# A change to a kernel

A Trainium2 kernel in Tile. Each change is traced through the code before it is run; then its result is given, and at the end why.

## The inputs

From the reference program:

~~~python
D_MODEL = 1024
BATCH = 1
SEQ = 256
DEPTH = 2
MEM_LEN = 256
DA_HEADS = 8
DA_HEAD_DIM = 64
DA_V_DIM = 2 * DA_HEAD_DIM
DA_WIDTH = DA_HEADS * DA_V_DIM
QK_WIDTH = DA_HEADS * 2 * DA_HEAD_DIM
LAMBDA_INIT_SCALE = 0.1
CONV_WIDTH = 512
CONV_K = 3
MEM_HEADS = 4
MEM_HEAD_DIM = 128
MEM_WIDTH = MEM_HEADS * MEM_HEAD_DIM
N_BRANCH = 3
ROPE_THETA = 10000.0
Q_BLOCK = 128
N_EXPERTS = 16
N_GROUPS = 4
EXPERTS_PER_GROUP = N_EXPERTS // N_GROUPS
TOP_K = 2
D_FF_EXPERT = 512
EXPERT_BLOCK = 128
LN_EPS = 1e-5
RMS_EPS = 1e-5
DEEPNORM_ALPHA = (2 * DEPTH) ** 0.25
DEEPNORM_BETA = (8 * DEPTH) ** -0.25
IN_SIZES = (QK_WIDTH, QK_WIDTH, DA_WIDTH, CONV_WIDTH, CONV_WIDTH, CONV_WIDTH, MEM_WIDTH, N_BRANCH * D_MODEL)
IN_COLS = sum(IN_SIZES)
IN_SPLITS = tuple(sum(IN_SIZES[:i + 1]) for i in range(len(IN_SIZES) - 1))
kernel_name = 'hybrid_diffattn_shortconv_memxattn_grouped_moe'
~~~

The reference program's inputs, by name, type and shape:

~~~text
x: float32 [1, 256, 1024]
mem: float32 [1, 256, 1024]
positions: int32 [1, 256]
w_in: float32 [2, 1024, 8192]
lambda_q1: float32 [2, 64]
lambda_k1: float32 [2, 64]
lambda_q2: float32 [2, 64]
lambda_k2: float32 [2, 64]
diff_subln_g: float32 [2, 128]
conv_w: float32 [2, 3, 512]
w_mem_kv: float32 [2, 1024, 1024]
w_br_attn: float32 [2, 1024, 1024]
w_br_conv: float32 [2, 512, 1024]
w_br_mem: float32 [2, 512, 1024]
w_out: float32 [2, 1024, 1024]
ln1_g: float32 [2, 1024]
ln1_b: float32 [2, 1024]
ln2_g: float32 [2, 1024]
ln2_b: float32 [2, 1024]
w_router: float32 [1024, 16]
router_bias: float32 [16]
w_exp_gate: float32 [2, 16, 1024, 512]
w_exp_up: float32 [2, 16, 1024, 512]
w_exp_down: float32 [2, 16, 512, 1024]
~~~

## The kernel

This version passes the check below. Parts that the changes do not touch are left out, as marked.

~~~python
import math
from contextlib import ExitStack, nullcontext
import numpy as np
import concourse.bass as bass
import concourse.tile as tile
from concourse import mybir
from concourse.bass import ds
from concourse._compat import with_exitstack
F32 = mybir.dt.float32
F32R = mybir.dt.float32r
BF = mybir.dt.bfloat16
I32 = mybir.dt.int32
AF = mybir.ActivationFunctionType
OP = mybir.AluOpType
AX = mybir.AxisListType
PE = mybir.EngineType.PE
D = 1024
S = 256
DEPTH = 2
H = 8
KD = D // 128
E = 16
EG = 4
CAP = 64
FF = 512
ALPHA = (2 * DEPTH) ** 0.25
EPS = 1e-5
NEG = -1.0e30
LAM = [0.8 - 0.6 * math.exp(-0.3 * l) for l in range(DEPTH)]
TWO_PI = 2.0 * math.pi
C1 = 6.28125
C2 = float(np.float32(math.floor((TWO_PI - C1) * 2 ** 20) / 2 ** 20))
C3 = float(np.float32(TWO_PI - C1 - C2))
MAGIC = 12582912.0
REV = (0, 0, 0, 0)
WARM = 0
EARLY = 0
NU = 5
GDVE = ()
BETWEEN = 3
AHEAD = 8
MORE = 3
STEADY = 9
HL_BUFS = 6
S_BUFS = 12
X_BUFS = 3
L_BUFS = 15
@with_exitstack
def trunk(ctx: ExitStack, tc: tile.TileContext, x, mem, positions, w_in, lq1, lk1, lq2, lk2, subln, conv_w,
          w_kv, w_ba, w_bc, w_bm, w_out, ln1_g, ln1_b, ln2_g, ln2_b, w_router, r_bias, w_eg, w_eu, w_ed,
          cst, out):
    nc = tc.nc
    const = ctx.enter_context(tc.tile_pool(name="const", bufs=1))
    sb = ctx.enter_context(tc.tile_pool(name="sb", bufs=1))
    ps = ctx.enter_context(tc.tile_pool(name="ps", bufs=1, space=bass.MemoryType.PSUM))
    ctx.enter_context(tc.manual_schedule(engines={PE}))
    def bank(shape, tag="g", dtype=F32):
        return ps.tile(shape, dtype, name="ps_" + tag, tag=tag, bufs=4)
    def big(shape, dtype, name):
        return sb.tile(shape, dtype, name=name, tag="L", bufs=L_BUFS)
    def small(shape, dtype, name):
        return sb.tile(shape, dtype, name=name, tag="S", bufs=S_BUFS)
    def other(shape, dtype, name):
        return sb.tile(shape, dtype, name=name, tag="X", bufs=X_BUFS)
    def row_bcast(src, n):
        return bass.AP(tensor=src.tensor, offset=src.offset, ap=[[0, 128], [1, n]])
    def ws(w, c0):
        return [((slice(0, 8),), w[:, c0:c0 + 256].rearrange("(k p) n -> p k n", p=128))], (8, 256)
    def mv(w, r0, c0):
        return [((slice(0, 4),), w[r0:r0 + 512, c0:c0 + 512].rearrange("(k p) n -> p k n", p=128))], (4, 512)
    def rows(w, r0):
        return [((slice(0, 2),), w[r0:r0 + 256, :].rearrange("(k p) n -> p k n", p=128))], (2, 1024)
    plan = []
    def plan_mem(l):
        plan.extend([ws(w_kv[l], 0), ws(w_kv[l], 256), mv(w_kv[l], 0, 512), mv(w_kv[l], 512, 512)])
    for l in range(DEPTH):
        wi = w_in[l]
        plan_mem(l)
        for p in range(4):
            plan += [ws(wi, p * 256), ws(wi, 1024 + p * 256)]
            if p % 2 == 0:
                c = 2048 + (p // 2) * 512
                plan += [mv(wi, 0, c), mv(wi, 512, c)]
        plan += [ws(wi, 4608), ws(wi, 4864)]
        for j in range(2):
            plan += [ws(wi, 4096 + j * 256), ws(wi, 3584 + j * 256), ws(wi, 3072 + j * 256)]
        for j in range(4):
            c = j * 256
            plan += [ws(wi, 5120 + i * 1024 + c) for i in range(3)]
            if 0 < j < 3:
                plan.append(rows(w_out[l], c - 256))
            plan.append(ws(w_ba[l], c))
            plan.append(([((slice(0, 4),), w_bc[l][:, c:c + 256].rearrange("(k p) n -> p k n", p=128)),
                          ((slice(4, 8),), w_bm[l][:, c:c + 256].rearrange("(k p) n -> p k n", p=128))],
                         (8, 256)))
        plan += [mv(w_eg[l][0], 0, 0)] if EARLY else []
        plan += [rows(w_out[l], 512), rows(w_out[l], 768)]
        plan += [] if EARLY else [mv(w_eg[l][0], 0, 0)]
        plan += [mv(w_eg[l][0], 512, 0)]
        for e in range(E):
            plan += [mv(w_eu[l][e], 0, 0), mv(w_eu[l][e], 512, 0)]
            if e + 1 < E:
                plan += [mv(w_eg[l][e + 1], 0, 0), mv(w_eg[l][e + 1], 512, 0)]
            plan += [mv(w_ed[l][e], 0, 0), mv(w_ed[l][e], 0, 512)]
    raws = {}
    state = {"fetched": 0, "taken": 0, "ahead": AHEAD}
    def fetch():
        i = state["fetched"]
        if i >= len(plan):
            return
        state["fetched"] = i + 1
        parts, (a, b) = plan[i]
        t = sb.tile([128, a, b], F32, name="raw", tag="L", bufs=L_BUFS)
        for (sl,), src in parts:
            nc.sync.dma_start(t[:, sl, :], src)
        raws[i] = t
    def ahead(n=None):
        if n is not None:
            state["ahead"] = n
        while state["fetched"] < min(len(plan), state["taken"] + state["ahead"]):
            fetch()
    def after(ins):
        return tc.issue_after(ins.ins) if ins is not None else nullcontext()
    def take(plain=False):
        i = state["taken"]
        state["taken"] = i + 1
        raw = raws.pop(i)
        a, b = plan[i][1]
        res = []
        for h in range(2):
            if (a, b) == (8, 256):
                src, shape = raw[:, :, h * 128:(h + 1) * 128], [128, 8, 128]
            else:
                src, shape = raw[:, h * (a // 2):(h + 1) * (a // 2), :], [128, a // 2, b]
                if plain and h:
                    res.append(src)
                    continue
            hi = sb.tile(shape, F32R, name="hi", tag="hi", bufs=HL_BUFS)
            lo = sb.tile(shape, F32R, name="lo", tag="lo", bufs=HL_BUFS)
            with after(state.get("act")):
                nc.scalar.activation(hi, src, AF.Copy)
            with after(state.get("dve")):
                nc.vector.tensor_tensor(lo, src, hi.bitcast(F32), op=OP.subtract)
            res.append((hi, lo))
        ahead()
        return res
    def split(hi, lo, src, scale=None):
        if scale is None:
            return (nc.scalar.activation(hi, src, AF.Copy),
                    nc.vector.tensor_tensor(lo, src, hi.bitcast(F32), op=OP.subtract))
        nc.scalar.activation(hi, src, AF.Copy, scale=scale)
        nc.vector.scalar_tensor_tensor(lo, src, scale, hi.bitcast(F32), op0=OP.mult, op1=OP.subtract)
    mm = nc.tensor.matmul
    def ws_block(dst, w, act, k0=0, n=8):
        (wh, wl), (ah, al) = w, act
        for k in range(n):
            mm(dst, wh[:, k0 + k, :], ah[:, k, :], start=(k == 0), stop=False)
            mm(dst, wh[:, k0 + k, :], al[:, k, :], start=False, stop=False)
        for k in range(n):
            mm(dst, wl[:, k0 + k, :], ah[:, k, :], start=False, stop=(k == n - 1))
    ones = const.tile([128, 128], F32, name="ones")
    jp = const.tile([128, 128], I32, name="jp")
    nc.gpsimd.iota(jp, pattern=[[1, 128]], base=0, channel_multiplier=-1)
    mts = {}
    def load_mem(l, eng):
        mt = big([128, 2, D], F32, "mt")
        for t in range(2):
            eng.dma_start(mt[:, t, :], mem[0, t * 128:(t + 1) * 128, :])
        mts[l] = mt
# ... lines 170 to 172 left out
    xt = big([128, 2, D], F32, "xt")
# ... lines 174 to 178 left out
    cc = const.tile([128, 2], F32, name="cc")
# ... lines 180 to 186 left out
        src = a if n > 1 else bass.AP(tensor=a.tensor, offset=a.offset, ap=[[128, 1], [1, 128]])
# ... lines 188 to 191 left out
    rb = const.tile([128, E], F32, name="rb")
    nc.gpsimd.dma_start(rb, row_bcast(r_bias, E))
    i64 = const.tile([128, CAP], F32, name="i64")
    nc.gpsimd.iota(i64, pattern=[[1, CAP]], base=1, channel_multiplier=0, allow_small_or_imprecise_dtypes=True)
    dec16 = const.tile([128, E], F32, name="dec16")
    nc.gpsimd.iota(dec16, pattern=[[-1, E]], base=E, channel_multiplier=0, allow_small_or_imprecise_dtypes=True)
    ident = const.tile([128, 128], F32, name="ident")
    nc.vector.tensor_scalar(ident, jp, 0.0, None, op0=OP.is_equal)
    identb = const.tile([128, 128], BF, name="identb")
    nc.vector.tensor_copy(identb, ident)
    before = const.tile([128, 128], BF, name="before")
    nc.vector.tensor_scalar(before, jp, 0.0, None, op0=OP.is_gt)
    cmask = const.tile([128, 128], F32, name="cmask")
    nc.vector.tensor_scalar(cmask, jp, 0.0, NEG, op0=OP.is_gt, op1=OP.mult)
    onesb = const.tile([128, 128], BF, name="onesb")
    nc.vector.memset(onesb, 1.0)
    nc.gpsimd.memset(ones, 1.0)
    mhalf = const.tile([128, 4], F32, name="mhalf")
    nc.gpsimd.memset(mhalf, -0.5)
    cmask2 = cmask[:, None, :].to_broadcast([128, 2, 128])
    def transposed(src):
        th, tl = big([128, KD, S], F32R, "th"), big([128, KD, S], F32R, "tl")
        for k in range(0, KD, 2):
            b = bank([128, 2, S])
            for a in range(2):
                for t in range(2):
                    nc.tensor.transpose(b[:, a, t * 128:(t + 1) * 128],
                                        src[:, t, (k + a) * 128:(k + a + 1) * 128], ident)
            state["last"] = split(th[:, k:k + 2, :], tl[:, k:k + 2, :], b)
        return th, tl
    def gain_shift(g, b):
        gb = big([128, 2, D], F32, "gb")
        nc.gpsimd.dma_start(gb[:, 0, :], row_bcast(g, D))
        nc.gpsimd.dma_start(gb[:, 1, :], row_bcast(b, D))
        return gb
    def rsqrt(v):
        nc.gpsimd.tensor_scalar(v, v, EPS, None, op0=OP.add)
        nc.gpsimd.tensor_tensor(v, v, mhalf[:, 0:1], op=OP.pow)
    def residual(xt, acc, st, t):
        sm = sb.tile([128, 2], F32, name="rsum", bufs=2)
        nm, rstd = st[:, 0, t:t + 1], st[:, 1, t:t + 1]
        for c in range(2):
            v = xt[:, t, c * 512:(c + 1) * 512]
            nc.vector.scalar_tensor_tensor(v, v, ALPHA, acc[c], op0=OP.mult, op1=OP.add, accum_out=sm[:, c:c + 1])
        nc.vector.tensor_scalar(nm, sm[:, 0:1], sm[:, 1:2], -1.0 / D, op0=OP.add, op1=OP.mult)
        sq = small([128, D], BF, "sqx")
        nc.scalar.activation(sq, xt[:, t, :], AF.Square, bias=nm, accum_out=rstd)
        nc.gpsimd.tensor_scalar(rstd, rstd, 1.0 / D, EPS, op0=OP.mult, op1=OP.add)
        nc.gpsimd.tensor_tensor(rstd, rstd, mhalf[:, 0:1], op=OP.pow)
    def normalise(xt, st, gb, t):
        v = xt[:, t, :]
        nc.vector.scalar_tensor_tensor(v, v, st[:, 0, t:t + 1], gb[:, 0, :], op0=OP.add, op1=OP.mult)
        nc.vector.scalar_tensor_tensor(v, v, st[:, 1, t:t + 1], gb[:, 1, :], op0=OP.mult, op1=OP.add)
    def layer_norm(xt, accs, gb):
        st = sb.tile([128, 2, 2, 6], F32, name="st")
        mvt = sb.tile([128, 2, 2], F32, name="mvt")
        for t in range(2):
            for c in range(2):
                v = xt[:, t, c * 512:(c + 1) * 512]
                nc.vector.scalar_tensor_tensor(v, v, ALPHA, accs[t][c], op0=OP.mult, op1=OP.add)
                nc.vector.bn_stats(st[:, t, c, :], v)
            nc.vector.bn_aggr(mvt[:, t, :], st[:, t])
            rsqrt(mvt[:, t, 1:2])
        for t in range(2):
            v = xt[:, t, :]
            nc.vector.scalar_tensor_tensor(v, v, mvt[:, t, 0:1], gb[:, 0, :], op0=OP.subtract, op1=OP.mult)
            nc.vector.scalar_tensor_tensor(v, v, mvt[:, t, 1:2], gb[:, 1, :], op0=OP.mult, op1=OP.add)
    kv = {}
    def mem_units(l):
        act = mT.pop(l)
        km = [small([128, 2, S], F32, "km") for _ in range(2)]
        vm = [small([128, 512], F32, "vm") for _ in range(2)]
        kv[l] = km, vm
        for j in range(2):
            b = bank([128, 2, S])
            w = take()
            for i in range(2):
                ws_block(b[:, i, :], w[i], act)
                yield 2600
            nc.scalar.activation(km[j], b, AF.Copy)
        yield from mv_units(act, vm)
    def mv_units(act, dsts):
# ... lines 274 to 289 left out
    mT = {0: transposed(mts.pop(0))}
    state["act"], state["dve"] = state["last"]
    units = mem_units(0)
    for _ in range(NU):
        next(units)
    state["act"] = state["dve"] = None
    xT = transposed(xt)
    for _ in units:
# ... lines 298 to 303 left out
    for name, quarter in (("sin", 0.0), ("cos", 0.25)):
# ... lines 305 to 319 left out
        tab = const.tile([128, S], F32, name=name)
# ... lines 321 to 328 left out
    def columns():
        b = bank([128, 62])
        nc.tensor.transpose(b, prow, ident[0:62, 0:62])
        pcol = const.tile([128, 62], F32, name="pcol")
        nc.vector.tensor_copy(pcol, b)
        lpr = const.tile([128, 2], F32, name="lpr")
# ... lines 335 to 338 left out
        for l in range(DEPTH):
            wg, wb = const.tile([128, KD, E], F32, name=f"wr{l}"), small([128, KD, E], F32, "wb")
# ... lines 341 to 345 left out
        par["subs"] = const.tile([128, DEPTH], F32, name="subs")
# ... lines 347 to 349 left out
    def sums(lpr, wbs):
        lexp = const.tile([128, 2, DEPTH], F32, name="lexp")
# ... lines 352 to 355 left out
        nlam = par["nlam"] = const.tile([128, DEPTH], F32, name="nlam")
# ... lines 357 to 360 left out
        mm(b, ones, wbs, start=True, stop=True)
        wsum = par["wsum"] = const.tile([128, DEPTH, E], F32, name="wsum")
        nc.scalar.activation(wsum, b[:, 0], AF.Copy)
        bw = par["bw"] = const.tile([128, DEPTH, E], F32, name="bw")
        nc.vector.tensor_tensor(bw, b[:, 1], rb[:, None, :].to_broadcast([128, DEPTH, E]), op=OP.add)
    def proj(l, xT, qk, vt, br, late2):
        def one():
            b = bank([128, 2, S])
            w = take()
            for i in range(2):
                ws_block(b[:, i, :], w[i], xT)
                yield 2600
            return b
# ... lines 374 to 413 left out
    def softmax_parts(b, width, scale, n=2):
        st = sb.tile([128, 3, 2], F32, name="smm", bufs=4)
        nc.vector.tensor_reduce(st[:, 0, :n], b, axis=AX.X, op=OP.max)
        nc.vector.tensor_scalar(st[:, 0, :n], st[:, 0, :n], -scale, None, op0=OP.mult)
        p = small([128, n, width], F32, "p")
        for c in range(n):
            nc.scalar.activation(p[:, c, :], b[:, c, :], AF.Exp, scale=scale, bias=st[:, 0, c:c + 1],
                                 accum_out=st[:, 1, c:c + 1])
        nc.vector.reciprocal(st[:, 2, :n], st[:, 1, :n])
        return p, st[:, 2, :]
    def attention(l, p, qk, vt, yT, fill, values):
# ... lines 425 to 427 left out
        for h in range(2):
            st = sb.tile([128, 3, 2, 2], F32, name="sm", bufs=4)
# ... lines 430 to 477 left out
        ss = sb.tile([128, 2, 2], F32, name="ss", bufs=2)
# ... lines 479 to 485 left out
        on = small([128, 2, 2, 128], F32, "on")
# ... lines 487 to 526 left out
    def mixers(l, xT, done):
# ... lines 528 to 530 left out
        def late():
            yT.extend([big([128, KD, S], F32R, "yh"), big([128, KD, S], F32R, "yl")])
        def late2():
            if "c" in br:
                return
            ch, cl = big([128, KD, S], F32R, "ch"), big([128, KD, S], F32R, "cl")
            br["c"] = ch[:, 0:4, :], cl[:, 0:4, :]
            br["m"] = ch[:, 4:8, :], cl[:, 4:8, :]
        gen = proj(l, xT, qk, vt, br, late2)
        def fill(ns):
            while ns > 0:
                try:
                    ns -= next(gen)
                except StopIteration:
                    return
        def values(i):
            while (i, "v") not in qk:
                next(gen)
# ... lines 549 to 563 left out
        for _ in gen:
            pass
        acc = None
        def out_proj(j):
            nonlocal acc
            if acc is None:
                acc = [[bank([128, 512], "acc") for _ in range(2)] for _ in range(2)]
            js = j if isinstance(j, tuple) else (j,)
            steps = []
            for j in js:
                w = take()
                m = ms[j]
                steps += [(j, i, a, ww) for i in range(2)
                          for a, ww in ((m[0], w[i][0]), (m[1], w[i][0]), (m[0], w[i][1]))]
            n = len(steps)
            for g in (range(2),) if len(js) == 1 else ((0,), (1,)):
                for s, (j, i, a, ww) in enumerate(steps):
                    for t in g:
                        for c in range(2):
                            mm(acc[t][c], a[:, i, t * 128:(t + 1) * 128], ww[:, 0, c * 512:(c + 1) * 512],
                               start=(j == 0 and s == 0), stop=(j == 3 and s == n - 1))
                    if len(js) > 1 and s == (n - 1, BETWEEN)[g[0]]:
                        done(g[0] and 2, acc)
                if len(js) > 1 and g[0]:
                    done(1, acc)
        ms = []
        for j in range(4):
# ... lines 591 to 603 left out
            for h in range(2):
                ws_block(prods[0][:, h, :], w[h], yT)
            w = take()
            for i, k0 in ((0, 0), (1, 4)):
                b = bank([128, 2, S])
                for h in range(2):
                    ws_block(b[:, h, :], w[h], br["c" if i == 0 else "m"], k0, 4)
                prods.append(b)
            for i in range(3):
                nc.vector.scalar_tensor_tensor(tg[i], tg[i], 1.0, prods[i], op0=OP.add, op1=OP.mult)
# ... lines 614 to 617 left out
            split(mh, ml, tg[0], 0.5)
            ms.append((mh, ml))
        ahead(AHEAD + MORE)
        first = [take()] if EARLY else []
        out_proj((2, 3))
        return first
        return acc
    def turn(xt, t, copies):
        rT = []
        for k in range(0, KD, 4):
            b = bank([128, 4, 128])
            for i in range(4):
                nc.tensor.transpose(b[:, i, :], xt[:, t, (k + i) * 128:(k + i + 1) * 128], ident)
            r = other([128, 4, 128], F32, "rT")
            if copies[k // 4]:
                nc.vector.tensor_copy(r, b)
            else:
                nc.scalar.activation(r, b, AF.Copy)
            rT.append(r)
        return rT
    def scores(l, rT, lt, t):
        b = bank([E, 128])
        for k in range(KD):
            mm(b, wr[l][:, k, :], rT[k // 4][:, k % 4, :], start=(k == 0), stop=(k == KD - 1))
        return nc.scalar.activation(lt[:, t * 128:(t + 1) * 128], b, AF.Copy)
    def route(l, lt, st):
        def rt(shape, name, dtype=F32):
            return sb.tile(shape, dtype, name=name)
# ... lines 646 to 656 left out
        T = range(2)
# ... lines 658 to 661 left out
        oh = [rt(sh, f"oh{i}") for i in range(2)]
        def first_of_max(src, i, dst):
            v.tensor_reduce(mx[:, i, :], src, axis=AX.X, op=OP.max)
            for t in T:
                v.scalar_tensor_tensor(key[:, t], src[:, t], col(i, t), dec16, op0=OP.is_equal, op1=OP.mult)
            v.tensor_reduce(mx[:, 2 + i, :], key, axis=AX.X, op=OP.max)
            for t in T:
                v.tensor_scalar(dst[:, t], key[:, t], col(2 + i, t), None, op0=OP.is_equal)
# ... lines 670 to 672 left out
        v.scalar_tensor_tensor(l2, oh[0], NEG, lg, op0=OP.mult, op1=OP.add)
        v.tensor_scalar(og, og, 1.0, -NEG, op0=OP.subtract, op1=OP.mult)
        v.tensor_tensor(l2.rearrange("p t (g e) -> p (t g) e", g=4), l2.rearrange("p t (g e) -> p (t g) e", g=4),
                        og.rearrange("p t g -> p (t g)")[:, :, None].to_broadcast([128, 8, 4]), op=OP.add)
        first_of_max(l2, 1, oh[1])
        v.tensor_add(asb, oh[0], oh[1])
        b = bank([128, 3, E])
        mm(b[:, 0, :], before, asb[:, 0, :], start=True, stop=True)
        mm(b[:, 1, :], onesb, asb[:, 0, :], start=True, stop=False)
        mm(b[:, 1, :], before, asb[:, 1, :], start=False, stop=True)
        mm(b[:, 2, :], onesb, asb[:, 0, :], start=True, stop=False)
        mm(b[:, 2, :], onesb, asb[:, 1, :], start=False, stop=True)
        slot = rt(sh, "slot")
        v.scalar_tensor_tensor(slot, b[:, 0:2, :], 1.0, asb, op0=OP.add, op1=OP.mult)
        yield slot
        cnti = rt([128, 1], "cnti", I32)
        v.tensor_reduce(cnti, b[:, 2, :], axis=AX.X, op=OP.max)
        g = nc.gpsimd
        w2, w1 = mx[:, 4, :], mx[:, 5, :]
        g.tensor_tensor(w2, mx[:, 1, :], mx[:, 0, :], op=OP.subtract)
        nc.scalar.activation(w2, w2, AF.Exp)
        g.tensor_scalar(w1, w2, 1.0, None, op0=OP.add)
        v.reciprocal(w1, w1)
        g.tensor_tensor(w2, w2, w1, op=OP.mult)
        gx, rem = rt(sh, "gx"), rt(sh, "rem")
        g.tensor_tensor(gw, oh[0], w1[:, :, None].to_broadcast(sh), op=OP.mult)
        g.tensor_tensor(rem, oh[1], w2[:, :, None].to_broadcast(sh), op=OP.mult)
        g.tensor_tensor(gw, gw, rem, op=OP.add)
        gp = rt([128, 2, E, 3], "gp", BF)
        g.tensor_copy(gp[:, :, :, 0], gw)
        g.tensor_tensor(rem, gw, gp[:, :, :, 0], op=OP.subtract)
        g.tensor_copy(gp[:, :, :, 1], rem)
        g.tensor_tensor(rem, rem, gp[:, :, :, 1], op=OP.subtract)
        g.tensor_copy(gp[:, :, :, 2], rem)
        g.tensor_scalar(gx, slot, CAP + 0.5, 1.0 / ALPHA, op0=OP.is_ge, op1=OP.mult)
        g.tensor_tensor(gx, gx, gw, op=OP.mult)
        yield gx, gp, cnti
    def overflow(l, xt, gx):
        xf = big([128, KD, S], F32, "xf")
        for k in range(0, KD, 2):
            b = bank([128, 2, S])
            for a in range(2):
                for t in range(2):
                    nc.tensor.transpose(b[:, a, t * 128:(t + 1) * 128],
                                        xt[:, t, (k + a) * 128:(k + a + 1) * 128], ident)
            nc.vector.tensor_copy(xf[:, k:k + 2, :], b)
        with tc.For_i(0, E, 1) as e:
            pr = []
            for w in (w_eg[l], w_eu[l]):
                b = [bank([128, FF]) for _ in range(2)]
                for k in range(KD):
                    wt = other([128, FF], F32, "wt")
                    nc.sync.dma_start(wt, w[ds(e, 1), k * 128:(k + 1) * 128, :].rearrange("o p n -> p (o n)"))
                    for t in range(2):
                        mm(b[t], xf[:, k, t * 128:(t + 1) * 128], wt, start=(k == 0), stop=(k == KD - 1))
                pr.append(b)
            hs = []
            for t in range(2):
                hx = other([128, FF], F32, "hx")
                nc.scalar.activation(hx, pr[0][t], AF.Silu)
                nc.vector.tensor_mul(hx, pr[1][t], hx)
                hs.append(hx)
            hT = big([128, 4, S], F32, "hTx")
            for t in range(2):
                b = bank([128, 4, 128])
                for f in range(4):
                    nc.tensor.transpose(b[:, f, :], hs[t][:, f * 128:(f + 1) * 128], ident)
                nc.vector.tensor_copy(hT[:, :, t * 128:(t + 1) * 128], b)
            for c in range(2):
                b = [bank([128, 512]) for _ in range(2)]
                for f in range(4):
                    wt = other([128, 512], F32, "wt")
                    nc.sync.dma_start(wt, w_ed[l][ds(e, 1), f * 128:(f + 1) * 128, c * 512:(c + 1) * 512]
                                      .rearrange("o p n -> p (o n)"))
                    for t in range(2):
                        mm(b[t], hT[:, f, t * 128:(t + 1) * 128], wt, start=(f == 0), stop=(f == 3))
                for t in range(2):
                    v = xt[:, t, c * 512:(c + 1) * 512]
                    nc.vector.scalar_tensor_tensor(v, b[t], gx[:, t, ds(e, 1)], v, op0=OP.mult, op1=OP.add)
    def warm(n):
        if n:
            b = bank([128, 4, 128])
            for _ in range(n):
                for i in range(4):
                    mm(b[:, i, :], identb, onesb, start=True, stop=True)
    def moe(l, xt, lt, st, gb, first):
        routing = route(l, lt, st)
        slot = next(routing)
        xh, xl = big([128, 2, D], F32R, "xh"), big([128, 2, D], F32R, "xl")
        for t in range(2):
            normalise(xt, st, gb, t)
            nc.scalar.activation(xh[:, t, :], xt[:, t, :], AF.Copy)
            nc.vector.tensor_tensor(xl[:, t, :], xt[:, t, :], xh[:, t, :].bitcast(F32), op=OP.subtract)
        PF, PD, XG, CT, GS = {}, {}, {}, {}, {}
        def places(g):
            pf = small([128, 2, EG, CAP], F32R, "pf")
            ins = nc.vector.tensor_tensor(pf, i64[:, None, None, :].to_broadcast([128, 2, EG, CAP]),
                                          slot[:, :, g * EG:(g + 1) * EG, None].to_broadcast([128, 2, EG, CAP]),
                                          op=OP.is_equal)
            if g == 0:
                state["dve"] = ins
            PF[g] = pf
        def gather(g):
            h = [big([128, 4, EG, 2 * CAP], F32R, f"xg{i}") for i in range(2)]
            h.append(small([128, 2, EG, CAP], F32, "xgf"))
            XG[g] = h
            pf = PF[g]
            for k in range(KD):
                yield
                b = bank([128, 2, EG, CAP])
                for i, xs in enumerate((xh, xl)):
                    full = k >= KD - 2
                    for t in range(2):
                        mm(b[:, 0 if full else i], xs[:, t, k * 128:(k + 1) * 128], pf[:, t],
                           start=(t == 0 and not (full and i)), stop=(t == 1 and not (full and not i)))
                if full:
                    src, dst = b[:, 0], h[2][:, k - KD + 2]
                else:
                    src, dst = b, h[k // 4][:, k % 4].rearrange("p e (h s) -> p h e s", h=2)
                if g == 0 and k in GDVE:
                    nc.vector.tensor_copy(dst, src)
                else:
                    nc.scalar.activation(dst, src, AF.Copy)
        def scatter_maps(g):
            pd = small([128, 2 * EG, 2, CAP], BF, "pd")
            nc.scalar.activation(pd, PF[g].bitcast(F32).rearrange("p t e s -> p (t e) s")[:, :, None, :]
                                 .to_broadcast([128, 2 * EG, 2, CAP]), AF.Copy)
            yield
            b = bank([128, EG, 4])
            for e in range(EG):
                for t in range(2):
                    mm(b[:, e, 0:3], pd[:, t * EG + e], gp[:, t, g * EG + e, :], start=(t == 0), stop=(t == 1))
            gs = sb.tile([128, EG], F32, name="gs", bufs=2)
            nc.vector.tensor_reduce(gs, b[:, :, 0:3], axis=AX.X, op=OP.add)
            GS[g] = gs
            CT[g] = [small([128, 2, S], F32R, "ct") for _ in range(2)]
            for e in range(0, EG, 2):
                yield
                b = bank([128, 2, S])
                for i in range(2):
                    for t in range(2):
                        mm(b[:, i, t * 128:(t + 1) * 128], pd[:, t * EG + e + i], identb, start=True, stop=True)
                nc.scalar.activation(CT[g][e // 2], b, AF.Copy)
        def group(g):
            places(g)
            yield from gather(g)
            yield from scatter_maps(g)
            yield
        state["ahead"] = STEADY
        prep = group(0)
        next(prep)
        gx, gp, cnti = next(routing)
        next(routing, None)
        for _ in range(KD):
            next(prep)
        acc = [[bank([128, 512], "acc") for _ in range(2)] for _ in range(2)]
        def up(e, mid=None):
            b = bank([128, FF])
            xg = XG[e // EG]
            w0 = first.pop() if first else take()
            w1 = take(plain=True)
            for n, w in enumerate((w0[0], w0[1], w1[0])):
                if n == 2:
                    for kk in range(2):
                        mm(b[0:CAP], xg[2][:, kk, e % EG, :], w1[1][:, kk, :], start=False, stop=False)
                    if mid is not None:
                        mid()
                for ww in w:
                    for kk in range(2):
                        mm(b, xg[n // 2][:, 2 * (n % 2) + kk, e % EG, :], ww[:, kk, :],
                           start=(n == 0 and kk == 0 and ww is w[0]), stop=(n == 2 and kk == 1 and ww is w[1]))
            r = small([CAP, FF], F32, "up")
            nc.scalar.activation(r, b[CAP:128], AF.Copy)
            nc.vector.tensor_tensor(r, b[0:CAP], r, op=OP.add)
            return r
        def hidden(gate):
            b = bank([128, 4, CAP])
            for f in range(4):
                nc.tensor.transpose(b[:, f, :], gate[:, f * 128:(f + 1) * 128], ident[0:CAP, 0:CAP])
            h = small([128, 4, 2 * CAP], F32R, "hT")
            split(h[:, :, 0:CAP], h[:, :, CAP:], b)
            return h
        def down(e, h):
            ys = []
            for c in range(2):
                b = bank([128, 512])
                w = take()
                for i in range(2):
                    for ww in w[i]:
                        for kk in range(2):
                            f = 2 * i + kk
                            mm(b, h[:, f, :], ww[:, kk, :], start=(f == 0 and ww is w[i][0]),
                               stop=(f == 3 and ww is w[i][1]))
                yh, yl = small([128, 512], F32R, "yh"), small([128, 512], F32R, "yl")
                split(yh, yl, b)
                ys.append((yh, yl))
            return ys
        def combine(e, ys):
            ct = CT[e // EG][e % EG // 2]
            for t in range(2):
                for c in range(2):
                    for i in range(2):
                        mm(acc[t][c], ct[:, e % 2, t * 128:(t + 1) * 128], ys[c][i],
                           start=(e == 0 and i == 0), stop=(e == E - 1 and i == 1))
        g_cur = up(0)
        state["act"] = state["dve"] = None
        for _ in prep:
            pass
        nc.scalar.activation(g_cur, g_cur, AF.Silu)
        pend = None
        for e in range(E):
            u = up(e)
            nc.vector.scalar_tensor_tensor(g_cur, u, GS[e // EG][0:CAP, e % EG:e % EG + 1], g_cur,
                                           op0=OP.mult, op1=OP.mult)
            hid, h = g_cur, []
            if e % EG == 0 and e // EG + 1 < E // EG:
                prep = group(e // EG + 1)
            if e % EG < 3:
                for _ in range(4):
                    next(prep, None)
            if e == E - 5:
                xt = big([128, 2, D], F32, "xt")
                for t in range(2):
                    nc.vector.tensor_tensor(xt[:, t, :], xl[:, t, :].bitcast(F32), xh[:, t, :].bitcast(F32),
                                            op=OP.add)
                most = nc.values_load(cnti[0:1, 0:1], min_val=0, max_val=S)
                with tc.If(most > CAP):
                    overflow(l, xt, gx)
            if e == E - 4 and l + 1 < DEPTH:
                load_mem(l + 1, nc.gpsimd)
            if e == E - 2 and l + 1 < DEPTH:
                mT[l + 1] = transposed(mts.pop(l + 1))
            if e + 1 < E:
                g_cur = up(e + 1, lambda: h.append(hidden(hid)))
                nc.scalar.activation(g_cur, g_cur, AF.Silu)
            else:
                h.append(hidden(hid))
            if pend is not None:
                combine(*pend)
            pend = e, down(e, h[0])
        combine(*pend)
        return xt, acc
    for l in range(DEPTH):
        gb, rT, st = [], [], sb.tile([128, 2, 2], F32, name="lnst", bufs=2)
        lt = small([E, S], F32, "lt")
        def done(t, acc):
            if t == 0:
                gb.append(gain_shift(ln1_g[l], ln1_b[l]))
            if t == 2:
                rT.append(turn(xt, 0, REV[0:2]))
                return
            residual(xt, acc[t], st, t)
            if t == 1:
                scores(l, rT[0], lt, 0)
                rT.append(turn(xt, 1, REV[2:4]))
                state["act"] = scores(l, rT[1], lt, 1)
        first = mixers(l, xT, done)
        xt, acc = moe(l, xt, lt, st, gb[0], first)
        layer_norm(xt, acc, gain_shift(ln2_g[l], ln2_b[l]))
        if l + 1 < DEPTH:
            units = mem_units(l + 1)
            ns = 0
            while ns < 10000:
                ns += next(units)
            xT = transposed(xt)
            for _ in units:
                pass
        else:
            for t in range(2):
                nc.sync.dma_start(out[0, t * 128:(t + 1) * 128, :], xt[:, t, :])
_INS = ['x', 'mem', 'positions', 'w_in', 'lambda_q1', 'lambda_k1', 'lambda_q2', 'lambda_k2', 'diff_subln_g',
        'conv_w', 'w_mem_kv', 'w_br_attn', 'w_br_conv', 'w_br_mem', 'w_out', 'ln1_g', 'ln1_b', 'ln2_g', 'ln2_b',
        'w_router', 'router_bias', 'w_exp_gate', 'w_exp_up', 'w_exp_down']
def _consts():
    inv = (10000.0 ** (-np.arange(0, 64, 2, dtype=np.float64) / 64)).astype(np.float32)
    sign = np.where((np.arange(128) // 32) % 2 == 0, -1.0, 1.0).astype(np.float32)
    return np.stack([np.tile(inv, 4), sign], axis=1)
def kernel(**inputs):
    import concourse.bacc as bacc
    from concourse.bass_utils import run_bass_kernel_spmd
    nc = bacc.Bacc("TRN2", target_bir_lowering=False, num_devices=1)
    arrays, args = {}, []
    for name in _INS:
        a = np.ascontiguousarray(inputs[name])
        arrays["in_" + name] = a
        args.append(nc.dram_tensor("in_" + name, a.shape, mybir.dt.from_np(a.dtype), kind="ExternalInput").ap())
    arrays["consts"] = _consts()
    args.append(nc.dram_tensor("consts", arrays["consts"].shape, F32, kind="ExternalInput").ap())
    args.append(nc.dram_tensor("out_0", (1, S, D), F32, kind="ExternalOutput").ap())
# ... lines 962 to 966 left out
~~~

## The check

Each version is built for the chip and then run in the instruction-level simulator with its race detector on. The run must end, and the outputs must be finite and agree with the reference within bounds. A version can fail by a data race, a semaphore race, a deadlock, NaN or inf, wrong values, a read of memory that it has not written, or a refusal by the build. The simulator fills memory that was never written with NaN and refuses most reads of bytes that still belong to an earlier tile. Tile gives a tile its slot at its first write; tiles of one tag take their slots in the order in which the code first writes them, while other ready work may be reordered; a deadlock over slots is found when the kernel is built.

## Change 1, to the kernel above

~~~diff
--- before.py
+++ after.py
@@ -34,9 +34,15 @@
 MAGIC = 12582912.0
 REV = (0, 0, 0, 0)
 WARM = 0
-EARLY = 0
+IFE = 13
+MAN = {PE, mybir.EngineType.DVE, mybir.EngineType.Activation}
+PU = 3
+PG = 3
+PH = 1
+PA = 1
+PC = 1
+PD = 1
 NU = 5
-GDVE = ()
 BETWEEN = 3
 AHEAD = 8
 MORE = 3
@@ -68,6 +74,8 @@
         return [((slice(0, 8),), w[:, c0:c0 + 256].rearrange("(k p) n -> p k n", p=128))], (8, 256)
     def mv(w, r0, c0):
         return [((slice(0, 4),), w[r0:r0 + 512, c0:c0 + 512].rearrange("(k p) n -> p k n", p=128))], (4, 512)
+    def part(w):
+        return [mv(w, 0, 0), mv(w, 512, 0) + (True,)]
     def rows(w, r0):
         return [((slice(0, 2),), w[r0:r0 + 256, :].rearrange("(k p) n -> p k n", p=128))], (2, 1024)
     plan = []
@@ -93,14 +101,13 @@
             plan.append(([((slice(0, 4),), w_bc[l][:, c:c + 256].rearrange("(k p) n -> p k n", p=128)),
                           ((slice(4, 8),), w_bm[l][:, c:c + 256].rearrange("(k p) n -> p k n", p=128))],
                          (8, 256)))
-        plan += [mv(w_eg[l][0], 0, 0)] if EARLY else []
         plan += [rows(w_out[l], 512), rows(w_out[l], 768)]
-        plan += [] if EARLY else [mv(w_eg[l][0], 0, 0)]
-        plan += [mv(w_eg[l][0], 512, 0)]
+        plan += part(w_eg[l][0])
         for e in range(E):
-            plan += [mv(w_eu[l][e], 0, 0), mv(w_eu[l][e], 512, 0)]
             if e + 1 < E:
-                plan += [mv(w_eg[l][e + 1], 0, 0), mv(w_eg[l][e + 1], 512, 0)]
+                plan += part(w_eu[l][e]) + part(w_eg[l][e + 1])
+            if e + 2 == E:
+                plan += part(w_eu[l][e + 1])
             plan += [mv(w_ed[l][e], 0, 0), mv(w_ed[l][e], 0, 512)]
     raws = {}
     state = {"fetched": 0, "taken": 0, "ahead": AHEAD}
@@ -109,7 +116,7 @@
         if i >= len(plan):
             return
         state["fetched"] = i + 1
-        parts, (a, b) = plan[i]
+        parts, (a, b) = plan[i][:2]
         t = sb.tile([128, a, b], F32, name="raw", tag="L", bufs=L_BUFS)
         for (sl,), src in parts:
             nc.sync.dma_start(t[:, sl, :], src)
@@ -121,29 +128,41 @@
             fetch()
     def after(ins):
         return tc.issue_after(ins.ins) if ins is not None else nullcontext()
-    def take(plain=False):
-        i = state["taken"]
-        state["taken"] = i + 1
-        raw = raws.pop(i)
-        a, b = plan[i][1]
-        res = []
-        for h in range(2):
-            if (a, b) == (8, 256):
-                src, shape = raw[:, :, h * 128:(h + 1) * 128], [128, 8, 128]
-            else:
-                src, shape = raw[:, h * (a // 2):(h + 1) * (a // 2), :], [128, a // 2, b]
-                if plain and h:
-                    res.append(src)
-                    continue
+    halves, ready = [], []
+    def pump(n=1):
+        while n > 0:
+            if not halves:
+                i = state["taken"]
+                if i == len(plan):
+                    return
+                state["taken"] = i + 1
+                raw = raws.pop(i)
+                a, b = plan[i][1]
+                for h in range(2):
+                    if (a, b) == (8, 256):
+                        halves.append((raw[:, :, h * 128:(h + 1) * 128], [128, 8, 128], False))
+                    else:
+                        halves.append((raw[:, h * (a // 2):(h + 1) * (a // 2), :], [128, a // 2, b],
+                                       h == 1 and len(plan[i]) > 2))
+            src, shape, _ = halves.pop(0)
             hi = sb.tile(shape, F32R, name="hi", tag="hi", bufs=HL_BUFS)
             lo = sb.tile(shape, F32R, name="lo", tag="lo", bufs=HL_BUFS)
             with after(state.get("act")):
                 nc.scalar.activation(hi, src, AF.Copy)
             with after(state.get("dve")):
                 nc.vector.tensor_tensor(lo, src, hi.bitcast(F32), op=OP.subtract)
-            res.append((hi, lo))
-        ahead()
-        return res
+            ready.append((hi, lo))
+            n -= 1
+            if halves and halves[0][2]:
+                ready.append(halves.pop()[0])
+            if not halves:
+                ahead()
+    def use():
+        if not ready:
+            pump()
+        return ready.pop(0)
+    def take():
+        return use(), use()
     def split(hi, lo, src, scale=None):
         if scale is None:
             return (nc.scalar.activation(hi, src, AF.Copy),
@@ -618,9 +637,7 @@
             split(mh, ml, tg[0], 0.5)
             ms.append((mh, ml))
         ahead(AHEAD + MORE)
-        first = [take()] if EARLY else []
         out_proj((2, 3))
-        return first
         return acc
     def turn(xt, t, copies):
         rT = []
@@ -755,7 +772,7 @@
             for _ in range(n):
                 for i in range(4):
                     mm(b[:, i, :], identb, onesb, start=True, stop=True)
-    def moe(l, xt, lt, st, gb, first):
+    def moe(l, xt, lt, st, gb):
         routing = route(l, lt, st)
         slot = next(routing)
         xh, xl = big([128, 2, D], F32R, "xh"), big([128, 2, D], F32R, "xl")
@@ -763,7 +780,7 @@
             normalise(xt, st, gb, t)
             nc.scalar.activation(xh[:, t, :], xt[:, t, :], AF.Copy)
             nc.vector.tensor_tensor(xl[:, t, :], xt[:, t, :], xh[:, t, :].bitcast(F32), op=OP.subtract)
-        PF, PD, XG, CT, GS = {}, {}, {}, {}, {}
+        PF, XG, CT, GS = {}, {}, {}, {}
         def places(g):
             pf = small([128, 2, EG, CAP], F32R, "pf")
             ins = nc.vector.tensor_tensor(pf, i64[:, None, None, :].to_broadcast([128, 2, EG, CAP]),
@@ -789,10 +806,7 @@
                     src, dst = b[:, 0], h[2][:, k - KD + 2]
                 else:
                     src, dst = b, h[k // 4][:, k % 4].rearrange("p e (h s) -> p h e s", h=2)
-                if g == 0 and k in GDVE:
-                    nc.vector.tensor_copy(dst, src)
-                else:
-                    nc.scalar.activation(dst, src, AF.Copy)
+                nc.scalar.activation(dst, src, AF.Copy)
         def scatter_maps(g):
             pd = small([128, 2 * EG, 2, CAP], BF, "pd")
             nc.scalar.activation(pd, PF[g].bitcast(F32).rearrange("p t e s -> p (t e) s")[:, :, None, :]
@@ -826,25 +840,34 @@
         for _ in range(KD):
             next(prep)
         acc = [[bank([128, 512], "acc") for _ in range(2)] for _ in range(2)]
-        def up(e, mid=None):
+        def up(e, mids=None):
             b = bank([128, FF])
             xg = XG[e // EG]
-            w0 = first.pop() if first else take()
-            w1 = take(plain=True)
-            for n, w in enumerate((w0[0], w0[1], w1[0])):
-                if n == 2:
-                    for kk in range(2):
-                        mm(b[0:CAP], xg[2][:, kk, e % EG, :], w1[1][:, kk, :], start=False, stop=False)
-                    if mid is not None:
-                        mid()
+            def one(n, w):
                 for ww in w:
                     for kk in range(2):
                         mm(b, xg[n // 2][:, 2 * (n % 2) + kk, e % EG, :], ww[:, kk, :],
                            start=(n == 0 and kk == 0 and ww is w[0]), stop=(n == 2 and kk == 1 and ww is w[1]))
+            one(0, use())
+            one(1, use())
+            w, plain = use(), use()
+            for kk in range(2):
+                mm(b[0:CAP], xg[2][:, kk, e % EG, :], plain[:, kk, :], start=False, stop=False)
+            if mids:
+                mids()
+            one(2, w)
+            return b
+        def copied(b):
             r = small([CAP, FF], F32, "up")
             nc.scalar.activation(r, b[CAP:128], AF.Copy)
+            return r
+        def total(b, r):
             nc.vector.tensor_tensor(r, b[0:CAP], r, op=OP.add)
             return r
+        def gated(e, u, g):
+            nc.vector.scalar_tensor_tensor(g, u, GS[e // EG][0:CAP, e % EG:e % EG + 1], g,
+                                           op0=OP.mult, op1=OP.mult)
+            return g
         def hidden(gate):
             b = bank([128, 4, CAP])
             for f in range(4):
@@ -852,20 +875,22 @@
             h = small([128, 4, 2 * CAP], F32R, "hT")
             split(h[:, :, 0:CAP], h[:, :, CAP:], b)
             return h
-        def down(e, h):
+        def down(h, between):
             ys = []
             for c in range(2):
                 b = bank([128, 512])
-                w = take()
                 for i in range(2):
-                    for ww in w[i]:
+                    w = use()
+                    for ww in w:
                         for kk in range(2):
                             f = 2 * i + kk
-                            mm(b, h[:, f, :], ww[:, kk, :], start=(f == 0 and ww is w[i][0]),
-                               stop=(f == 3 and ww is w[i][1]))
+                            mm(b, h[:, f, :], ww[:, kk, :], start=(f == 0 and ww is w[0]),
+                               stop=(f == 3 and ww is w[1]))
                 yh, yl = small([128, 512], F32R, "yh"), small([128, 512], F32R, "yl")
                 split(yh, yl, b)
                 ys.append((yh, yl))
+                if c == 0:
+                    between()
             return ys
         def combine(e, ys):
             ct = CT[e // EG][e % EG // 2]
@@ -874,43 +899,61 @@
                     for i in range(2):
                         mm(acc[t][c], ct[:, e % 2, t * 128:(t + 1) * 128], ys[c][i],
                            start=(e == 0 and i == 0), stop=(e == E - 1 and i == 1))
-        g_cur = up(0)
+        g = up(0)
+        g = total(g, copied(g))
         state["act"] = state["dve"] = None
         for _ in prep:
             pass
-        nc.scalar.activation(g_cur, g_cur, AF.Silu)
-        pend = None
-        for e in range(E):
-            u = up(e)
-            nc.vector.scalar_tensor_tensor(g_cur, u, GS[e // EG][0:CAP, e % EG:e % EG + 1], g_cur,
-                                           op0=OP.mult, op1=OP.mult)
-            hid, h = g_cur, []
-            if e % EG == 0 and e // EG + 1 < E // EG:
-                prep = group(e // EG + 1)
-            if e % EG < 3:
-                for _ in range(4):
-                    next(prep, None)
-            if e == E - 5:
-                xt = big([128, 2, D], F32, "xt")
-                for t in range(2):
-                    nc.vector.tensor_tensor(xt[:, t, :], xl[:, t, :].bitcast(F32), xh[:, t, :].bitcast(F32),
-                                            op=OP.add)
-                most = nc.values_load(cnti[0:1, 0:1], min_val=0, max_val=S)
-                with tc.If(most > CAP):
-                    overflow(l, xt, gx)
-            if e == E - 4 and l + 1 < DEPTH:
-                load_mem(l + 1, nc.gpsimd)
-            if e == E - 2 and l + 1 < DEPTH:
-                mT[l + 1] = transposed(mts.pop(l + 1))
-            if e + 1 < E:
-                g_cur = up(e + 1, lambda: h.append(hidden(hid)))
-                nc.scalar.activation(g_cur, g_cur, AF.Silu)
-            else:
-                h.append(hidden(hid))
-            if pend is not None:
-                combine(*pend)
-            pend = e, down(e, h[0])
-        combine(*pend)
+        nc.scalar.activation(g, g, AF.Silu)
+        pump(3)
+        ctx2 = tc.manual_schedule(engines=MAN) if MAN else nullcontext()
+        with ctx2:
+            pend, u = None, None
+            for e in range(E):
+                if e + 1 < E:
+                    u = up(e)
+                    pump(PU)
+                    u = total(u, copied(u))
+                h = gated(e, u, g)
+                if e % EG == 0 and e // EG + 1 < E // EG:
+                    prep = group(e // EG + 1)
+                if e % EG < 3:
+                    for _ in range(4):
+                        next(prep, None)
+                if e == E - 5:
+                    xt = big([128, 2, D], F32, "xt")
+                    for t in range(2):
+                        nc.vector.tensor_tensor(xt[:, t, :], xl[:, t, :].bitcast(F32), xh[:, t, :].bitcast(F32),
+                                                op=OP.add)
+                if e == E - 4 and l + 1 < DEPTH:
+                    load_mem(l + 1, nc.gpsimd)
+                if e == E - 2 and l + 1 < DEPTH:
+                    mT[l + 1] = transposed(mts.pop(l + 1))
+                hT = []
+                if e + 1 < E:
+                    def middle():
+                        pump(PG)
+                        hT.append(hidden(h))
+                        pump(PH)
+                    gb_ = up(e + 1, middle)
+                    r = copied(gb_)
+                    pump(PA)
+                    g = total(gb_, r)
+                    nc.scalar.activation(g, g, AF.Silu)
+                else:
+                    hT.append(hidden(h))
+                if pend is not None:
+                    combine(*pend)
+                if e + 2 == E:
+                    u = up(e + 1)
+                    u = total(u, copied(u))
+                pump(PC)
+                pend = e, down(hT[0], lambda: pump(PD))
+                if e == IFE:
+                    most = nc.values_load(cnti[0:1, 0:1], min_val=0, max_val=S)
+                    with tc.If(most > CAP):
+                        overflow(l, xt, gx)
+            combine(*pend)
         return xt, acc
     for l in range(DEPTH):
         gb, rT, st = [], [], sb.tile([128, 2, 2], F32, name="lnst", bufs=2)
@@ -926,8 +969,8 @@
                 scores(l, rT[0], lt, 0)
                 rT.append(turn(xt, 1, REV[2:4]))
                 state["act"] = scores(l, rT[1], lt, 1)
-        first = mixers(l, xT, done)
-        xt, acc = moe(l, xt, lt, st, gb[0], first)
+        mixers(l, xT, done)
+        xt, acc = moe(l, xt, lt, st, gb[0])
         layer_norm(xt, acc, gain_shift(ln2_g[l], ln2_b[l]))
         if l + 1 < DEPTH:
             units = mem_units(l + 1)
~~~

### Trace

1. Hunks in order.
   - Constants: `EARLY` and `GDVE` go. `IFE = 13`, `MAN` and the pump counts arrive.
   - `part(w)` adds a third plan field marking a plain second half.
   - Plan: per expert the order is now up e, gate e+1, (up 15 when e = 14), down e.
   - `fetch` slices `plan[i][:2]`, tag "L" (15 slots).
   - `take(plain)` becomes `pump`/`use`/`take`, tags "hi" and "lo" (6 each).
   - `mixers` and `moe` lose `first`; `gather` always copies on ScalarE.
   - `up` is split into `up`, `copied` and `total`, and the loop's inline multiply becomes `gated`; `down` gets `between`.
   - The expert loop runs with PE, DVE and Activation in written order, pumps at set points, and moves the `If` with `overflow` from e = 11 to the end of e = 13.

2. Does each `use()` get the weight it expects? Before the loop `up(0)` consumes gate 0. For e = 0..13 the loop consumes up e, gate e+1, down e. At e = 14 it takes up 14, gate 15, up 15 (`if e + 2 == E`), down 14; at e = 15 only down 15. The plan has the same sequence. Within a part, `pump` appends pair, pair, pair, then the plain half, and `w, plain = use(), use()` pops the third pair and the plain view. These agree. At e = 15, `u` is the up-15 total and `g` the gate-15 silu, both set in e = 14.

3. Can a pump ask for a seventh "hi" slot before an older pair's matmuls? `pump(3)` leaves 3 pairs (up 0). In trip 0 `up(0)` takes them (0), `pump(PU)` gives 3, and `up(1, middle)` takes 3 with `w` still unused. `middle` then holds w + 3 + 1 = 5. After `one(2, w)` there are 4; `PA` makes 5, `PC` makes 6. `down` uses 2 (4), `PD` makes 5, then 2 more are used (3). The cycle repeats with a peak of 6 of 6. At e = 14: 3, 0, 3, then 5 with w, 4, 5 after `PA`, 2 after up 15, 3, 1, 2, 0. At e = 15 never more than 2. This fits, and `ready` is empty for the next layer's `take()`.

4. Generator counts. `group` yields 8 times in `gather`, 3 times in `scatter_maps`, then once: 12. Four `next` calls at e%4 = 0, 1, 2 make 12, so XG, GS and CT of the next group exist before `up(e+1, middle)` at e = 3. The names have writers before their readers.

5. "S" slots at e = 2, the tight trip: xgf0, two ct0, xgf1, pd1, two ct1, four pending ys and the gated `h` total 12. The first transposes of `hidden` and the ct matmuls free pd and h before hT and the gate's `r` finish needing slots. It fits in `S_BUFS = 12`.

6. "L" slots while a group is gathered. A plain half keeps its raw tile after that tile's one pair is made, while `ahead()` has already fetched up to taken + 9. At e = 1, after `pump(PU)`: 9 untaken raws, 1 plain raw, two XG0, xh, xl, XG1[0] = 15. The k = 4 copy needs XG1[1], a sixteenth. Does that stop everything? ScalarE waits there in written order. PE goes on: k = 4, 5, 6 take three "g" banks and `up(2)` takes the fourth. Its three pairs were already pumped, so its plain matmuls run, the plain raw is released, and the copy gets its slot. A late raw fetch at e = 2 likewise only waits for that release.

7. "L" at e = 14, `transposed(mts.pop(1))` in layer 0: 9 raws, 1 plain, two XG3, xt, mt, th = 15, and tl is a sixteenth. The four pairs of transposes fill four "g" banks without evacuation, after which mt has no reader left and gives tl its slot. This does not lock.

8. "L" at the `If`, end of e = 13, layer 0. The third eu14 pair is pumped in `between`: `PA` made tile 0's first half, `PC` its second, `PD` tile 1's first half. That last pump also appends the plain half, empties `halves` and calls `ahead()`. The nine untaken tiles are eg15 (2), eu15 (2), ed14 (2), ed15 (2) and the first `plan_mem(1)` tile. Live tiles before the `If`:
   - nine fetched raws;
   - the eu14 raw holding the plain half, read only in `up(14)` after the `If`;
   - two XG3 tiles, read by `up(14)` and `up(15)`;
   - `xt`, made at e = 11 and used by `overflow` and `layer_norm`;
   - `mt`, loaded at e = 12 (`load_mem(l + 1, nc.gpsimd)`) and read at e = 14.
   That is 14. xh, xl and XG2 are already free.

9. `overflow` then writes `xf = big(...)`, the fifteenth, and inside `For_i` writes `hT = big([128, 4, S], F32, "hTx")` while `xf` is needed by every trip: the sixteenth. Can any of the 14 be released meanwhile? The raws and plain half end only with pumps and matmuls written after the `If`; XG3 and mt with matmuls and transposes after it; xt and xf are in use inside. The `If` block is one scheduling unit and keeps its place in PE's written order, so later PE work cannot run ahead as in steps 6 and 7. Slots are first written in code order, so the raws and mt cannot be put behind `xf`. No release exists for `hTx`.

10. Is the count consistent with the unchanged kernel? There the block stood at e = 11, after `up(11)` had used its plain half and before `load_mem`: 9 raws, two XG3, xt, xf, hTx = 14 of 15. The move adds the mt tile and the pumped-ahead plain raw, which gives 16. In layer 1 the plan ends sooner: 8 raws, plain, two XG3, xt, xf, hTx = 14, which fits. Only layer 0 fails, and the slots are needed at build time whether or not the branch is taken.

11. PSUM in the block: `pr` holds four "g" banks, and all earlier "g" tiles have been evacuated by then, so no obstacle lies there. Operands of the split-out helpers keep their engines and memories; GpSimd gets no PSUM operand.

12. Weighing: weight order, hi/lo, S and PSUM counts hold. The layer-0 "L" demand inside the moved `If` is 16 against `L_BUFS = 15` with nothing to release, on every schedule that keeps code order. The forecast is a slot deadlock found while the kernel is built. The remaining doubt is an unseen scheduling freedom around the `If`.

Verdict before the run: it deadlocks (chance of passing: 14 in 100).

### Result

The version deadlocked.

~~~text
DeadlockException: Deadlock detected!
Tile xf_5862 (needed by I-5861, BassTileConditionalBlock from kernel.py::954) is waiting for a slot of tag 'L' of pool 'sb' (bufs=15); only 14 of that tag's slots are held (by mt_5615, raw_5637, raw_5655, raw_5681, raw_5700, raw_5738, raw_5744, raw_5769, raw_5787, raw_5813, raw_5832, xg0_5006, xg1_5007, xt_5480), but this control-flow block can't start until as many are free as its body uses.
If the tiles on a line above must be live at the same time, raise bufs= for their tag or give some of them another tag.
  line 1005, in kernel: with tile.TileContext(nc) as tc:
~~~

## Trying a fix

Steps 8 and 9 found this fault. The message's 14 holders are their ten raws (nine fetched, one plain half), `xg0_5006`, `xg1_5007`, `xt_5480` and `mt_5615`; the block needs `xf` and `hTx` too. One slot must be freed; deferring `mt` past the `If` leaves `IFE = 13` and `L_BUFS` intact.

~~~diff
--- before.py
+++ after.py
@@ -926,5 +926,5 @@
                         nc.vector.tensor_tensor(xt[:, t, :], xl[:, t, :].bitcast(F32), xh[:, t, :].bitcast(F32),
                                                 op=OP.add)
-                if e == E - 4 and l + 1 < DEPTH:
+                if e == E - 2 and l + 1 < DEPTH:
                     load_mem(l + 1, nc.gpsimd)
                 if e == E - 2 and l + 1 < DEPTH:
~~~

Before the block 13 "L" slots are held, so `xf` and `hTx` make 15 of 15. At e = 14 `mt` and `th` bring the count to 15, and `tl` takes the slot of `mt` after its transposes fill four "g" banks. This exact fit and the block's own need for four "g" banks were hidden until now. The later load only makes the transposes wait for its data. The remaining risk is a second shortage at these full counts. Chance of passing: 72 in 100.

The patched version passed the check.

The run confirms that the block gets both slots and that the full counts at e = 14 build; the patched version was not run on a chip. The patch cures the fault, keeps `IFE = 13` and adds no order beyond the moved load. It gives up the overlap of the `mt` load with the work of e = 12 and 13, since `transposed` now follows it in the same trip.

## Why change 1 failed

The deciding rule is in the message: the block "can't start until as many are free as its body uses". The slots of `xf` and `hTx` are thus needed together at entry, and readers written after the block cannot release any. In the kernel before the change, two positions protected these lines: the `If` came after `up(11)` had read its plain half, and before `load_mem`.

On a chip. The build stops while the instructions are being ordered, so no program exists and nothing reaches a chip.

The trace in hindsight. Steps 8 and 9 decided it. Step 10's sums of 14 for the unchanged kernel and 14 for layer 1 also hold.

Step 9 is false in one detail: "`xf = big(...)`, the fifteenth" has `xf` taking a slot and only `hTx` stuck. In the message `xf` itself waits, because the block needs two free slots at entry and one is free.

The result settles step 12's doubt about "an unseen scheduling freedom around the `If`". Steps 6 and 7 describe waits that the message does not name. The patched version keeps `MAN` and transposes `mt` at the same e = 14, and it builds, so neither wait locks there. No second fault showed.

To carry over. When a conditional block is moved under Tile, with the engines in written order, count per tag the tiles live at its new place whose last reader is in the block or written after it, including loads and pumped-ahead views, and add all the further slots that its body uses, whether or not the branch is taken.
